# A change to a kernel

A Trainium2 kernel in Tile. Each change is traced through the code before it is run; then its result is given, and at the end why.

## The inputs

From the reference program:

~~~python
D_MODEL = 1024
BATCH = 1
SEQ = 1024
DEPTH = 2
MIX_WIDTH = D_MODEL
ATT_WIDTH = MIX_WIDTH // 2
FOURIER_WIDTH = MIX_WIDTH - ATT_WIDTH
N_HEADS = 8
HEAD_DIM = ATT_WIDTH // (2 * N_HEADS)
V_HEAD_DIM = 2 * HEAD_DIM
N_FGROUPS = 4
FGROUP_DIM = FOURIER_WIDTH // N_FGROUPS
IN_COLS = 3 * ATT_WIDTH + FOURIER_WIDTH
D_FF = ((8 * D_MODEL + 3 * 256 - 1) // (3 * 256)) * 256
Q_BLOCK = 128
LN_EPS = 1e-5
SUBLN_EPS = 1e-5
ALPHA = (2.0 * DEPTH) ** 0.25
BETA = (8.0 * DEPTH) ** -0.25
LAMBDA_STD = 0.1
kernel_name = 'hymba_diffattn_fnet_deepnorm_encoder'
_drawn_inputs = setup_inputs
def setup_inputs(seed: int = 0) -> dict:
    key = jax.random.key(seed)
    ks = jax.random.split(key, 16)
    f32 = jnp.float32
    nrm = lambda k, shape: jax.random.normal(k, shape, f32)
    return {
        'x': nrm(ks[0], (BATCH, SEQ, D_MODEL)),
        'ln_in_g': 1.0 + 0.01 * nrm(ks[1], (D_MODEL,)),
        'ln_in_b': 0.01 * nrm(ks[2], (D_MODEL,)),
        'w_in': nrm(ks[3], (DEPTH, D_MODEL, IN_COLS)) * D_MODEL ** -0.5,
        'lam_params': LAMBDA_STD * nrm(ks[4], (DEPTH, 4, HEAD_DIM)),
        'subln_g': 1.0 + 0.01 * nrm(ks[5], (DEPTH, V_HEAD_DIM)),
        'w_f': nrm(ks[6], (DEPTH, N_FGROUPS, FGROUP_DIM, FGROUP_DIM)) * FGROUP_DIM ** -0.5,
        'b_f': 0.01 * nrm(ks[7], (DEPTH, FOURIER_WIDTH)),
        'w_o': nrm(ks[8], (DEPTH, MIX_WIDTH, D_MODEL)) * (MIX_WIDTH ** -0.5 * BETA),
        'ln1_g': 1.0 + 0.01 * nrm(ks[9], (DEPTH, D_MODEL)),
        'ln1_b': 0.01 * nrm(ks[10], (DEPTH, D_MODEL)),
        'w_gu': nrm(ks[11], (DEPTH, D_MODEL, 2 * D_FF)) * D_MODEL ** -0.5,
        'w_down': nrm(ks[12], (DEPTH, D_FF, D_MODEL)) * (D_FF ** -0.5 * BETA),
        'ln2_g': 1.0 + 0.01 * nrm(ks[13], (DEPTH, D_MODEL)),
        'ln2_b': 0.01 * nrm(ks[14], (DEPTH, D_MODEL)),
    }
def setup_inputs(seed=0):
    import zlib
    import numpy as np
    out = dict(_drawn_inputs(seed))
    spreads = {}
    factors = {'ln_in_g': 4.741,
     'ln_in_b': 2.824,
     'lam_params': 4.736,
     'subln_g': 35.763,
     'b_f': 33.919,
     'ln1_g': 3.685,
     'ln1_b': 3.479,
     'ln2_g': 3.815,
     'ln2_b': 3.603}
    for name, (base, spread) in spreads.items():
        noise = np.random.default_rng([zlib.crc32(name.encode()), seed]).standard_normal(out[name].shape)
        drawn = base * np.exp(spread * noise) if base else spread * noise
        out[name] = __import__('jax').numpy.asarray(drawn.astype(out[name].dtype))
    for name, factor in factors.items():
        out[name] = (out[name] * factor).astype(out[name].dtype)
    return out
~~~

## The kernel

This version passes the check below.

~~~python
import itertools
import math
from contextlib import ExitStack
import numpy as np
import concourse.bass as bass
import concourse.tile as tile
from concourse import mybir
from concourse.masks import make_identity
from concourse._compat import with_exitstack
F32 = mybir.dt.float32
F16 = mybir.dt.float16
F32R = mybir.dt.float32r
AF = mybir.ActivationFunctionType
ALU = mybir.AluOpType
AX = mybir.AxisListType
P = 128
S = 1024
D = 1024
DEPTH = 2
NT = S // P
ND = D // P
ATT = 512
NH = 8
HD = 32
VD = 64
NG = 4
DFF = 2816
NF = DFF // P
QW = 2
TILES = [4, 5, 6, 7, 0, 1, 2, 3]
HOLD = 5
OFF = [(5, 4), (5, 4), (5, 4), (2, 1)]
GROUPS = [1] + [2] * 9 + [3]
LOOK = 4
ALPHA = (2.0 * DEPTH) ** 0.25
EPS = 1e-5
LAM_INIT = [0.8 - 0.6 * math.exp(-0.3 * l) for l in range(DEPTH)]
BIG = 3.0e38
def f32(t):
    return t.bitcast(F32)
@with_exitstack
def encoder(ctx: ExitStack, tc: tile.TileContext, x, ln_in_g, ln_in_b, w_in, lam_params, subln_g,
            w_f, b_f, w_o, ln1_g, ln1_b, w_gu, w_down, ln2_g, ln2_b, dist_c, dft_c, grp_c, qsc_c, out):
    nc = tc.nc
    sb = ctx.enter_context(tc.tile_pool(name="sb", bufs=1))
    ps = ctx.enter_context(tc.tile_pool(name="ps", bufs=1, space=bass.MemoryType.PSUM))
    dr = ctx.enter_context(tc.tile_pool(name="dr", bufs=1, space=bass.MemoryType.DRAM))
    BUFS = {"v": 8, "stk": 4, "stq": 4, "aT": 6, "E": 6, "raw": 4, "w": 2, "st": 2, "su": 2, "on": 3, "dist": 1, "ot": 1}
    cnt = [0]
    def nm(s):
        cnt[0] += 1
        return f"{s}_{cnt[0]}"
    swap = [0]
    def blk(tag, shape=(P, 1024), dt=F32):
        if tag == "s":
            swap[0] ^= 1
            tag = ("su", "st")[swap[0]]
        return sb.tile(list(shape), dt, tag=tag, name=nm(tag), bufs=BUFS[tag])
    def small(shape, tag, bufs, dt=F32):
        return sb.tile(list(shape), dt, tag=tag, name=nm(tag), bufs=bufs)
    alt = [0]
    def bank(tag=None):
        if tag is None:
            alt[0] ^= 1
            tag = ("mm", "tr")[alt[0]]
        return ps.tile([P, 512], F32, tag=tag, name=nm(tag), bufs=2)
    def dbank():
        return ps.tile([P, 1024], F32, tag="S", name=nm("S"), bufs=2)
    def load(o, i):
        nc.sync.dma_start(out=o, in_=i)
    ident = sb.tile([P, P], F32, tag="ident", name="ident")
    make_identity(nc, ident)
    zero = sb.tile([P, 2], F32, tag="zero", name="zero")
    nc.gpsimd.memset(zero, 0.0)
    mhalf = sb.tile([P, 1], F32, tag="mhalf", name="mhalf")
    nc.gpsimd.memset(mhalf, -0.5)
    qsc = sb.tile([P, NH // 2], F32, tag="qsc", name="qsc")
    load(qsc, qsc_c)
    bfT = sb.tile([P, DEPTH, NG], F32, tag="bfT", name="bfT")
    subg = sb.tile([P, DEPTH], F32, tag="subg", name="subg")
    nlam = sb.tile([P, DEPTH], F32, tag="nlam", name="nlam")
    lams = sb.tile([P, DEPTH, 2], F32, tag="lams", name="lams")
    hTh = sb.tile([P, ND, S], F32R, tag="hTh", name="hTh")
    hTl = sb.tile([P, ND, S], F32R, tag="hTl", name="hTl")
    h_dram = dr.tile([NT, P, D], F32, tag="h_dram", name="h_dram")
    u_dram = dr.tile([NG, P, S], F32, tag="u_dram", name="u_dram")
    a_dram = dr.tile([NH, P, ATT], F32, tag="a_dram", name="a_dram")
    def split(hi, lo, src, hi_eng, lo_eng):
        if hi_eng is nc.scalar:
            nc.scalar.copy(hi, src)
        else:
            hi_eng.tensor_copy(out=hi, in_=src)
        lo_eng.tensor_tensor(out=lo, in0=src, in1=f32(hi), op=ALU.subtract)
    def mm3(o, ah, al, bh, bl, start, stop):
        nc.tensor.matmul(o, ah, bh, start=start, stop=False)
        nc.tensor.matmul(o, ah, bl, start=False, stop=False)
        return nc.tensor.matmul(o, al, bh, start=False, stop=stop)
    def load_params():
        lamp = blk("raw", (P, DEPTH, 4 * HD))
        lamm = blk("raw", (P, DEPTH, 2, HD))
        for l in range(DEPTH):
            load(bfT[:, l, :], b_f[l].rearrange("(g p) -> p g", p=P))
            for half in range(2):
                load(subg[half * VD:(half + 1) * VD, l:l + 1], subln_g[l].rearrange("(d o) -> d o", o=1))
            load(lamp[:, l, :], lam_params[l].rearrange("a d -> (a d)").partition_broadcast(P))
        lv = lamp.rearrange("p l (a b d) -> p l a b d", a=2, b=2)
        for l in range(DEPTH):
            nc.vector.tensor_tensor(out=lamm[:, l], in0=lv[:, l, :, 0, :], in1=lv[:, l, :, 1, :], op=ALU.mult)
            nc.vector.tensor_reduce(out=lams[:, l, :], in_=lamm[:, l], op=ALU.add, axis=AX.X)
            nc.scalar.activation(lams[:, l, :], lams[:, l, :], AF.Exp)
            nc.vector.tensor_tensor(out=nlam[:, l:l + 1], in0=lams[:, l, 1:2], in1=lams[:, l, 0:1], op=ALU.subtract)
            nc.vector.tensor_scalar_add(nlam[:, l:l + 1], nlam[:, l:l + 1], -LAM_INIT[l])
            nc.vector.tensor_scalar_mul(subg[:, l:l + 1], subg[:, l:l + 1], 1.0 - LAM_INIT[l])
    def load_dist():
        dist = blk("dist", (P, 2048), F16)
        for c in range(4):
            t = blk("raw", (P, 480))
            load(t, dist_c[:, c * 480:(c + 1) * 480])
            nc.vector.tensor_copy(out=dist[:, c * 480:(c + 1) * 480], in_=t)
        return dist
    def load_ln(g, b):
        t = [blk("E"), blk("E")]
        load(t[0], g.partition_broadcast(P))
        load(t[1], b.partition_broadcast(P))
        return t
    def layer_norm(r, gb, eng=None):
        st = small([P, 2, 6], "bst", 4)
        for k in range(2):
            nc.vector.bn_stats(out=st[:, k, :], in_=r[:, k * 512:(k + 1) * 512])
        mv = small([P, 4], "bmv", 4)
        nc.vector.bn_aggr(out=mv[:, 0:2], in_=st)
        rs, nmr = mv[:, 2:3], mv[:, 3:4]
        nc.vector.tensor_scalar_add(rs, mv[:, 1:2], EPS)
        nc.gpsimd.tensor_tensor(out=rs, in0=rs, in1=mhalf, op=ALU.pow)
        nc.vector.scalar_tensor_tensor(out=nmr, in0=mv[:, 0:1], scalar=-1.0, in1=rs, op0=ALU.mult, op1=ALU.mult)
        nc.scalar.activation(r, r, AF.Identity, bias=nmr, scale=rs)
        nc.vector.tensor_tensor(out=r, in0=r, in1=gb[0], op=ALU.mult)
        (eng or nc.gpsimd).tensor_tensor(out=r, in0=r, in1=gb[1], op=ALU.add)
    def transpose_in(r, i):
        for half in range(2):
            pt = bank("tr").rearrange("p (a b) -> p a b", a=4)
            for j in range(4):
                c = (half * 4 + j) * P
                nc.tensor.transpose(pt[:, j, :], r[:, c:c + P], ident)
            hi = hTh[:, half * 4:half * 4 + 4, i * P:(i + 1) * P]
            lo = hTl[:, half * 4:half * 4 + 4, i * P:(i + 1) * P]
            split(hi, lo, pt, nc.scalar, nc.vector)
    VH = 256
    def load_v(l):
        ts = []
        for k in range(4):
            t = blk("E", (P, 2, 2, VH), F32R)
            raw = blk("raw", (P, 2, VH))
            load(raw, w_in[l, k * 256:(k + 1) * 256, 2 * ATT:2 * ATT + VH].rearrange("(a p) c -> p a c", p=P))
            split(t[:, 0], t[:, 1], raw, nc.scalar, nc.vector if k % 2 else nc.gpsimd)
            ts.append(t)
        return ts
    def proj_v(i, ws):
        o = bank()[:, 0:VH]
        sl = slice(i * P, (i + 1) * P)
        for dt in range(ND):
            w = ws[dt // 2]
            mm3(o, hTh[:, dt, sl], hTl[:, dt, sl], w[:, 0, dt % 2, :], w[:, 1, dt % 2, :], dt == 0, dt == ND - 1)
        t = blk("v", (P, 4, 4, VD), F32R)
        src = o.rearrange("p (a b d) -> p a b d", a=2, b=2)
        split(t[:, 0:2, 0::3, :], t[:, 0:2, 1:3, :], src, nc.scalar, nc.vector)
        return t
    def load_w128(l, c0, tag="w"):
        wh = blk(tag, (P, ND, P), F32R)
        wl = blk(tag, (P, ND, P), F32R)
        for part in range(2):
            raw = blk("raw", (P, 4, P))
            load(raw, w_in[l, part * 512:part * 512 + 512, c0:c0 + P].rearrange("(a p) c -> p a c", p=P))
            split(wh[:, part * 4:part * 4 + 4, :], wl[:, part * 4:part * 4 + 4, :], raw, nc.scalar, nc.gpsimd)
        return wh, wl
    def proj_t(wh, wl, half, o):
        sl = slice(half * 512, half * 512 + 512)
        for dt in range(ND):
            mm3(o, wh[:, dt, :], wl[:, dt, :], hTh[:, dt, sl], hTl[:, dt, sl], dt == 0, dt == ND - 1)
            if dt < ND - 1:
                yield
    def proj_qk(l, pair, stacks):
        srcs = []
        for qk in range(2):
            wh, wl = load_w128(l, qk * ATT + pair * P, "aT" if pair == 0 and qk else "w")
            hi = blk("s", (P, S), F32R)
            lo = blk("s", (P, S), F32R)
            for half in range(2):
                o = bank("mm")
                sl = slice(half * 512, half * 512 + 512)
                yield from proj_t(wh, wl, half, o)
                if qk == 0:
                    sc = qsc[:, pair:pair + 1]
                    nc.scalar.activation(hi[:, sl], o, AF.Copy, scale=sc)
                    nc.vector.scalar_tensor_tensor(out=lo[:, sl], in0=o, scalar=sc, in1=f32(hi[:, sl]),
                                                   op0=ALU.mult, op1=ALU.subtract)
                else:
                    split(hi[:, sl], lo[:, sl], o, nc.scalar, nc.vector)
                if half == 0 or qk == 0:
                    yield
            srcs.append((hi, hi, lo, lo) if qk == 0 else (hi, lo, hi, lo))
        for c in range(4):
            for qk in range(2):
                t = blk(("stk", "stq")[qk], (P, S), F32R)
                for j in range(4):
                    load(f32(t[j * HD:(j + 1) * HD, :]), f32(srcs[qk][j][c * HD:(c + 1) * HD, :]))
                stacks[qk].append(t)
        yield
    def proj_vt(l, pair, vs):
        wh, wl = load_w128(l, 2 * ATT + pair * P)
        for half in range(2):
            o = bank("mm")
            yield from proj_t(wh, wl, half, o)
            t = blk("raw", (P, 512))
            nc.scalar.copy(t, o)
            yield
            pt = bank("mm").rearrange("p (a b d) -> p a b d", a=4, b=2)
            for j in range(4):
                nc.tensor.transpose(pt[:, j], t[:, j * P:(j + 1) * P], ident)
            for j in range(4):
                v = vs[half * 4 + j]
                split(v[:, pair, 0::3, :], v[:, pair, 1:3, :], pt[:, j], nc.scalar, nc.vector)
    def proj_u(l, g):
        wh, wl = load_w128(l, 3 * ATT + g * P)
        for half in range(2):
            o = bank("mm")
            yield from proj_t(wh, wl, half, o)
            t = blk("raw", (P, 512))
            nc.scalar.copy(t, o)
            load(u_dram[g][:, half * 512:half * 512 + 512], t)
            yield
    anchor = [None]
    def step(gen):
        with tc.issue_after(anchor[0].ins):
            next(gen, None)
    def scores(blk_, c):
        h, qt, stacks = blk_["h"], blk_["qt"], blk_["stacks"]
        qs, ks = stacks[0][(h % 2) * 2 + c], stacks[1][(h % 2) * 2 + c]
        s = dbank()
        for half in range(2):
            anchor[0] = nc.tensor.matmul(s[:, half * 512:half * 512 + 512], qs[:, qt * P:qt * P + P],
                                         ks[:, half * 512:half * 512 + 512], start=True, stop=True)
        blk_["s"].append(s)
    def bias_min(blk_, c):
        h, qt, s = blk_["h"], blk_["qt"], blk_["s"][c]
        mn = small([P, 1], "mn", 8)
        e = blk("E")
        nc.vector.tensor_tensor_reduce(
            out=e, in0=s, in1=blk_["dist"][:, 896 - P * qt:896 - P * qt + S], op0=ALU.add, op1=ALU.min,
            scale=2.0 ** -(h + 1), scalar=BIG, accum_out=mn)
        blk_["mn"].append(mn)
        blk_["e"].append(e)
    def expo(blk_, c):
        if c == 0:
            blk_["z"] = small([P, 2], "z", 8)
        e = blk_["e"][c]
        nc.scalar.activation(e, e, AF.Exp, bias=blk_["mn"][c], scale=-1.0, accum_out=blk_["z"][:, c:c + 1])
    def combine(blk_):
        z, es, n = blk_["z"], blk_["e"], blk_["n"]
        rho = small([P, 1], "rho", 6)
        nc.vector.reciprocal(rho, z[:, 1:2])
        nc.vector.scalar_tensor_tensor(out=rho, in0=z[:, 0:1], scalar=nlam[:, blk_["l"]:blk_["l"] + 1], in1=rho,
                                       op0=ALU.mult, op1=ALU.mult)
        z2 = blk_["head"]["z2"][:, blk_["qt"]:blk_["qt"] + 1]
        nc.gpsimd.tensor_tensor(out=z2, in0=z[:, 0:1], in1=z[:, 0:1], op=ALU.mult)
        if n % OFF[n // 16][0] < OFF[n // 16][1]:
            nc.gpsimd.tensor_scalar(out=es[1], in0=es[1], scalar1=rho, scalar2=1.0, op0=ALU.mult, op1=ALU.mult)
            nc.gpsimd.tensor_tensor(out=es[0], in0=es[0], in1=es[1], op=ALU.add)
        else:
            nc.vector.scalar_tensor_tensor(out=es[0], in0=es[1], scalar=rho, in1=es[0], op0=ALU.mult, op1=ALU.add)
    def transpose_a(blk_, kh):
        pt = bank("tr").rearrange("p (a b) -> p a b", a=4)
        for j in range(4):
            c0 = (kh * 4 + j) * P
            anchor[0] = nc.tensor.transpose(pt[:, j, :], blk_["e"][0][:, c0:c0 + P], ident)
        blk_["pt"].append(pt)
    def evac_hi(blk_, kh):
        grp, qq = blk_["grp"], blk_["n"] % QW
        if qq == 0:
            grp["aT"].append([blk("aT", (P, 4, QW * P), F32R) for _ in range(2)])
        nc.scalar.copy(grp["aT"][kh][0][:, :, qq * P:qq * P + P], blk_["pt"][kh])
    def evac_lo(blk_, kh):
        qs = slice((blk_["n"] % QW) * P, (blk_["n"] % QW) * P + P)
        hi, lo = blk_["grp"]["aT"][kh]
        nc.vector.tensor_tensor(out=lo[:, :, qs], in0=blk_["pt"][kh], in1=f32(hi[:, :, qs]), op=ALU.subtract)
    def attn_v(blk_, kh):
        grp, h = blk_["grp"], blk_["h"]
        if kh == 0:
            grp["o"] = bank("mm")
        o = grp["o"][:, :QW * P]
        for kt in range(kh * 4, kh * 4 + 4):
            vt = blk_["vs"][kt].rearrange("p a b d -> p (a b d)")[:, h * P:(h + 1) * P]
            for part in range(2):
                nc.tensor.matmul(o, vt, grp["aT"][kh][part][:, kt % 4, :], start=(kt == 0 and part == 0),
                                 stop=(kt == NT - 1 and part == 1))
    def evac_o(blk_):
        grp = blk_["grp"]
        grp["ot"] = blk_["ot"][:, (blk_["n"] // QW) % 2, :]
        nc.scalar.copy(grp["ot"], grp["o"][:, :QW * P])
    def transpose_o(blk_):
        grp = blk_["grp"]
        grp["po"] = bank("mm").rearrange("p (a b) -> p a b", a=4)
        for qq in range(QW):
            nc.tensor.transpose(grp["po"][:, qq, :], grp["ot"][:, qq * P:qq * P + P], ident)
    def fold_o(blk_):
        pt, hd = blk_["grp"]["po"], blk_["head"]
        if "onat" not in hd:
            full = blk("on", (P, NT + 1, VD))
            hd["full"], hd["onat"] = full, full[:, 1:, :]
            if blk_["h"] == NH - 1:
                nc.gpsimd.memset(full[:, 0, :], 0.0)
        q0 = blk_["qt"] - (QW - 1)
        dst = hd["onat"][:, q0:q0 + QW, :]
        nc.scalar.copy(dst, pt[:, 0:QW, VD:2 * VD])
        nc.vector.tensor_tensor(out=dst, in0=pt[:, 0:QW, 0:VD], in1=dst, op=ALU.add)
    def norm_a(hd, q0, n):
        onat = hd["onat"][:, q0:q0 + n, :]
        sq = blk("on", (P, n, VD))
        nc.gpsimd.tensor_tensor(out=sq, in0=onat, in1=onat, op=ALU.mult)
        rs = small([P, n], "rs", 2)
        nc.vector.tensor_reduce(out=rs, in_=sq, op=ALU.add, axis=AX.X)
        nc.vector.tensor_scalar_mul(rs, rs, 1.0 / VD)
        nc.vector.scalar_tensor_tensor(out=rs, in0=hd["z2"][:, q0:q0 + n], scalar=EPS, in1=rs, op0=ALU.mult,
                                       op1=ALU.add)
        nc.gpsimd.tensor_tensor(out=rs, in0=rs, in1=mhalf.broadcast_to([P, n]), op=ALU.pow)
        nc.vector.tensor_tensor(out=onat, in0=onat, in1=rs.unsqueeze(2).broadcast_to([P, n, VD]), op=ALU.mult)
    def emit_half(l, h, hd, half):
        rows = slice((h % 2) * VD, (h % 2) * VD + VD)
        pt = bank("tr")
        for j in range(4):
            k = half * 4 + j
            if h % 2 == 0:
                nc.tensor.transpose(pt[rows, j * P:(j + 1) * P], hd["onat"][:, k, :], ident)
            else:
                win = hd["full"].rearrange("p k d -> p (k d)")[:, k * VD:(k + 2) * VD]
                nc.tensor.transpose(pt[:, j * P:(j + 1) * P], win, ident)
        g = subg[rows, l:l + 1]
        sl = slice(half * 512, half * 512 + 512)
        nc.scalar.activation(hTh[rows, h // 2, sl], pt[rows, :], AF.Copy, scale=g)
        nc.vector.scalar_tensor_tensor(out=hTl[rows, h // 2, sl], in0=pt[rows, :], scalar=g,
                                       in1=f32(hTh[rows, h // 2, sl]), op0=ALU.mult, op1=ALU.subtract)
    def reload(l, pair):
        g = subg[:, l:l + 1]
        for half in range(2):
            t = blk("raw", (P, 4, P))
            for b in range(2):
                src = a_dram[2 * pair + b].rearrange("p (q d) -> p q d", q=NT)
                load(t[:, :, b * VD:b * VD + VD], src[:, half * 4:half * 4 + 4, :])
            pt = bank("tr")
            for j in range(4):
                nc.tensor.transpose(pt[:, j * P:(j + 1) * P], t[:, j, :], ident)
            sl = slice(half * 512, half * 512 + 512)
            nc.scalar.activation(hTh[:, pair, sl], pt, AF.Copy, scale=g)
            nc.vector.scalar_tensor_tensor(out=hTl[:, pair, sl], in0=pt, scalar=g, in1=f32(hTh[:, pair, sl]),
                                           op0=ALU.mult, op1=ALU.subtract)
    def attention(l, vs, dist, first):
        stacks = [first] + [[[], []] for _ in range(3)]
        heads = [{} for _ in range(NH)]
        blocks = []
        ot = blk("ot", (P, 2, QW * P))
        n = 0
        for h in range(NH):
            for qt in range(NT):
                if qt % QW == 0:
                    grp = {"aT": []}
                blocks.append({"l": l, "h": h, "qt": qt, "n": n, "grp": grp, "vs": vs, "stacks": stacks[h // 2],
                               "head": heads[h], "dist": dist, "ot": ot, "s": [], "mn": [], "e": [], "pt": []})
                n += 1
        plan = [[proj_qk(l, 1, stacks[1]), proj_vt(l, 2, vs), proj_u(l, 0)],
                [proj_qk(l, 2, stacks[2]), proj_vt(l, 3, vs), proj_u(l, 1)],
                [proj_qk(l, 3, stacks[3]), proj_u(l, 2), proj_u(l, 3)],
                [fourier(l)]]
        hs = []
        up = Up(l, hs)
        wo = out_proj(l, hs, up)
        late = []
        gen = iter(())
        NB = len(blocks)
        def at(k, odd=False):
            return [blocks[k]] if 0 <= k < NB and (not odd or k % QW == QW - 1) else []
        for t in range(NB + 8):
            if t % 16 == 0:
                for _ in gen:
                    pass
                if t < NB:
                    gen = itertools.chain(*plan[t // 16])
                if t // 16 == 3:
                    gen = itertools.chain(gen, itertools.takewhile(lambda x: x != "loads", wo))
                if t // 16 == 4:
                    gen = itertools.takewhile(lambda x: x != "late", wo)
            if t < NB and t % NT == 0:
                heads[t // NT]["z2"] = small([P, NT], "z2", 3)
            for b in at(t):
                scores(b, 0)
            for b in at(t - 1):
                expo(b, 1)
            for b in at(t - 3):
                transpose_a(b, 0)
            for b in at(t):
                bias_min(b, 0)
            for b in at(t - 4, True):
                attn_v(b, 0)
            step(gen)
            for b in at(t - 3):
                evac_hi(b, 0)
                evac_lo(b, 0)
            for b in at(t):
                scores(b, 1)
                expo(b, 0)
            for b in at(t - 3):
                transpose_a(b, 1)
            for b in at(t):
                bias_min(b, 1)
            for b in at(t - 4, True):
                attn_v(b, 1)
            step(gen)
            for b in at(t - 5, True):
                transpose_o(b)
            for b in at(t - 3):
                evac_hi(b, 1)
                evac_lo(b, 1)
            for b in at(t - 4, True):
                evac_o(b)
            for b in at(t - 1):
                combine(b)
            step(gen)
            for b in at(t - 6, True):
                fold_o(b)
                h, qt, hd = b["h"], b["qt"], b["head"]
                if h >= NH - 2 and qt % 4 == 3:
                    norm_a(hd, qt - 3, 4)
                    late.append((h, hd, qt // 4))
                if h < NH - 2 and qt == NT - 1:
                    norm_a(hd, 0, NT)
                    load(a_dram[h].rearrange("p (q d) -> p q d", q=NT), hd["onat"])
            step(gen)
        for _ in gen:
            pass
        for h, hd, half in late:
            emit_half(l, h, hd, half)
        for _ in wo:
            pass
        return hs, up
    def fourier(l):
        raw = blk("s")
        load(raw, dft_c[:, 0:1024])
        split(hTh[:, 0, :], hTl[:, 0, :], raw, nc.scalar, nc.vector)
        raw = blk("s", (P, 768))
        load(raw, dft_c[:, 1024:1792])
        split(hTh[:, 1, 0:768], hTl[:, 1, 0:768], raw, nc.scalar, nc.vector)
        tab = [t[:, 0:2, :].rearrange("p a b -> p (a b)") for t in (hTh, hTl)]
        gt = blk("raw", (P, 3, P))
        load(gt, grp_c.rearrange("p (a c) -> p a c", a=3))
        wf = blk("raw", (P, NG, P))
        load(wf, w_f[l].rearrange("g k d -> k g d"))
        for j in range(3):
            o = bank("mm")
            nc.tensor.matmul(o, gt[:, j, :], wf.rearrange("p g d -> p (g d)"), start=True, stop=True)
            cs = slice((j % 2) * 512, (j % 2) * 512 + 512)
            split(hTh[:, 2 + j // 2, cs], hTl[:, 2 + j // 2, cs], o, nc.scalar, nc.vector)
            yield
        add, sub = ALU.add, ALU.subtract
        def tt(o, a, b, op):
            nc.gpsimd.tensor_tensor(out=o, in0=a, in1=b, op=op)
        def one(o, a):
            nc.gpsimd.tensor_copy(out=o, in_=a)
        mids = []
        for g in range(NG):
            u = blk("s")
            load(u, u_dram[g])
            s = blk("s", (P, 2, 512))
            tt(s[:, 0, :], u[:, 0:512], u[:, 512:1024], add)
            tt(s[:, 1, :], u[:, 0:512], u[:, 512:1024], sub)
            f = blk("s")
            up, um = s[:, 0, :], s[:, 1, :]
            tt(f[:, 1:256], um[:, 1:256], um[:, 257:512][:, ::-1], sub)
            one(f[:, 0:1], um[:, 0:1])
            tt(f[:, 256:511], um[:, 1:256], um[:, 257:512][:, ::-1], add)
            one(f[:, 511:512], um[:, 256:257])
            tt(f[:, 768:1024], up[:, 0:256], up[:, 256:512], add)
            v = u[:, 0:256]
            tt(v, up[:, 0:256], up[:, 256:512], sub)
            tt(f[:, 513:640], v[:, 1:128], v[:, 129:256][:, ::-1], sub)
            one(f[:, 512:513], v[:, 0:1])
            tt(f[:, 640:767], v[:, 1:128], v[:, 129:256][:, ::-1], add)
            one(f[:, 767:768], v[:, 128:129])
            lh, ll = blk("w", (P, 8, P), F32R), blk("w", (P, 8, P), F32R)
            for half in range(2):
                pt = bank("mm").rearrange("p (a b) -> p a b", a=4)
                for j in range(4):
                    c = (half * 4 + j) * P
                    nc.tensor.transpose(pt[:, j, :], f[:, c:c + P], ident)
                hs_ = slice(half * 4, half * 4 + 4)
                split(lh[:, hs_, :], ll[:, hs_, :], pt, nc.scalar, nc.vector)
                yield
            def dft(o, terms):
                for n, (k, c0, w) in enumerate(terms):
                    mm3(o, lh[:, k, :], ll[:, k, :], tab[0][:, c0:c0 + w], tab[1][:, c0:c0 + w], n == 0,
                        n == len(terms) - 1)
            fh, fl = blk("s", (P, 2, 512), F32R), blk("s", (P, 2, 512), F32R)
            o = bank("mm")
            dft(o[:, 0:256], [(0, 0, 256), (1, 256, 256)])
            yield
            dft(o[:, 256:512], [(2, 512, 256), (3, 768, 256)])
            yield
            split(fh[:, :, 0:256], fl[:, :, 0:256], o.rearrange("p (a b) -> p a b", a=2), nc.scalar, nc.vector)
            o = bank("mm").rearrange("p (a b c) -> p a b c", a=2, b=2)
            dft(o[:, 0, 0, :], [(4, 1024, 128)])
            dft(o[:, 1, 0, :], [(5, 1152, 128)])
            yield
            dft(o[:, :, 1, :], [(6, 1280, 256), (7, 1536, 256)])
            yield
            split(fh[:, :, 256:512].rearrange("p a (b c) -> p a b c", b=2),
                  fl[:, :, 256:512].rearrange("p a (b c) -> p a b c", b=2), o, nc.scalar, nc.vector)
            mid = small([P, 2, 2], "mid", 4, F32R)
            for part, t in enumerate((fh, fl)):
                nc.vector.tensor_copy(out=mid[:, part, :], in_=f32(t[:, 1, 384:385]).broadcast_to([P, 2]))
                nc.vector.tensor_copy(out=t[:, 1, 384:385], in_=zero[:, 0:1])
            A = [t[:, 2, g * P:(g + 1) * P] for t in (hTh, hTl)]
            nB = [t[:, 2, 512 + g * P:512 + (g + 1) * P] for t in (hTh, hTl)]
            Bp = [t[:, 3, g * P:(g + 1) * P] for t in (hTh, hTl)]
            mh, ml = hTh[:, 4 + g, :], hTl[:, 4 + g, :]
            bias = bfT[:, l, g:g + 1]
            def evac(view, src, psum=False, mh=mh, ml=ml, bias=bias):
                dh, dl = view(mh), view(ml)
                if psum:
                    nc.scalar.activation(dh, src, AF.Identity, bias=bias)
                    nc.vector.scalar_tensor_tensor(out=dl, in0=src, scalar=bias, in1=f32(dh), op0=ALU.add,
                                                   op1=ALU.subtract)
                else:
                    split(dh, dl, src, nc.scalar, nc.gpsimd)
            def q4(t, a, n, r):
                return t.rearrange("p (k r) -> p r k", r=4)[:, r, a:a + n]
            for rev in range(2):
                B = Bp if rev else nB
                ob = bank("mm")
                mm3(ob, A[0], A[1], fh[:, 0, :], fl[:, 0, :], True, False)
                yield
                mm3(ob, B[0], B[1], fh[:, 1, :], fl[:, 1, :], False, True)
                o = blk("raw", (P, 512))
                nc.scalar.activation(o, ob, AF.Identity, bias=bias)
                if not rev:
                    evac(lambda t: t[:, 0:512].rearrange("p (k e) -> p k e", e=2)[:, :, 1], o[:, 0:256])
                    evac(lambda t: q4(t, 0, 128, 2), o[:, 256:384])
                    evac(lambda t: q4(t, 0, 128, 0), o[:, 384:512])
                else:
                    evac(lambda t: t[:, 512:1024].rearrange("p (k e) -> p k e", e=2)[:, :, 1][:, ::-1], o[:, 0:256])
                    evac(lambda t: q4(t, 128, 128, 2)[:, ::-1], o[:, 256:384])
                    evac(lambda t: q4(t, 129, 127, 0)[:, ::-1], o[:, 385:512])
                yield
            mids.append((mid, A, evac))
        o = bank("mm")
        for g, (mid, A, evac) in enumerate(mids):
            mm3(o[:, 2 * g:2 * g + 2], A[0], A[1], mid[:, 0, :], mid[:, 1, :], True, True)
        for g, (mid, A, evac) in enumerate(mids):
            evac(lambda t: t[:, 512:513], o[:, 2 * g:2 * g + 1], True)
        yield
    def reloads(l):
        for pair in range(3):
            reload(l, pair)
            yield
    def out_proj(l, hs, up):
        ws = []
        order = [4, 5, 6, 7, 0, 1, 2, 3]
        gb = None
        for n, e in enumerate(order):
            if n == 5:
                yield "loads"
                gb = load_ln(ln1_g[l], ln1_b[l])
            tag = ("stk", "stk", "w", "s", "s", "stq", "stq", "aT")[n]
            wh, wl = blk(tag, (P, 1024), F32R), blk(tag, (P, 1024), F32R)
            for part in range(2):
                raw = blk("raw", (P, 512))
                cs = slice(part * 512, part * 512 + 512)
                load(raw, w_o[l, e * P:(e + 1) * P, cs])
                split(wh[:, cs], wl[:, cs], raw, nc.scalar, nc.gpsimd)
            ws.append((wh, wl))
        def part(i, o, ns):
            sl = slice(i * P, (i + 1) * P)
            for n in ns:
                e = order[n]
                for half in range(2):
                    cs = slice(half * 512, half * 512 + 512)
                    mm3(o[:, cs], hTh[:, e, sl], hTl[:, e, sl], ws[n][0][:, cs], ws[n][1][:, cs], n == 0, n == ND - 1)
                yield
        def close(i, o):
            r = blk("v")
            load(r, h_dram[i])
            nc.vector.scalar_tensor_tensor(out=r, in0=r, scalar=ALPHA, in1=o, op0=ALU.mult, op1=ALU.add)
            layer_norm(r, gb, nc.vector if i >= NT - 2 else None)
            hs.append(r)
            if i == 3:
                up.prepare()
            if i >= 2:
                up.operands(i - 2)
        os = [dbank(), dbank()]
        for i in range(2):
            yield from part(i, os[i], range(NG))
        yield from reloads(l)
        for i in range(2):
            yield from part(i, os[i], range(NG, ND - 1))
        yield "late"
        for i in range(2):
            for _ in part(i, os[i], [ND - 1]):
                pass
            close(i, os[i])
        for i in range(2, NT):
            o = dbank()
            for _ in part(i, o, range(ND)):
                pass
            close(i, o)
        up.operands(NT - 2)
        up.begin()
        for m in ORDER[:2]:
            up.product(0, m, None)
        for i in range(4, NT):
            if i == NT - 1:
                up.operands(i)
            up.sums(i, ((7, T1, T1),))
    H = 512
    T0, T1 = slice(0, H), slice(H, 2 * H)
    K0, K1 = slice(0, 4), slice(4, 8)
    ORDER = [2, 4, 5, 3, 6, 1, 7]
    LEFT = {1: ("00", "11", ALU.add), 2: ("01", "11", ALU.add), 3: ("00", None, None), 4: ("11", None, None),
            5: ("00", "10", ALU.add), 6: ("01", "00", ALU.subtract), 7: ("10", "11", ALU.subtract)}
    SUMS = {1: [("g0", 1), ("u1", 1)], 2: [("u0", 1), ("u1", -1)], 3: [("g1", 1), ("u1", 1)],
            4: [("g0", 1), ("u0", 1)], 5: [("g0", -1), ("g1", 1)], 6: [("u1", 1)], 7: [("g0", 1)]}
    class Up:
        def __init__(self, l, hs):
            self.l, self.hs = l, hs
            self.raw, self.left, self.open = {}, {}, set()
        def operand(self, src, hi, lo):
            pt = bank().rearrange("p (a b) -> p a b", a=4)
            for j in range(4):
                nc.tensor.transpose(pt[:, j, :], src[:, j * P:(j + 1) * P], ident)
            split(hi, lo, pt, nc.scalar, nc.vector)
        def prepare(self):
            t = blk("dist", (P, 2, H))
            self.temp, self.wraw = t[:, 0].rearrange("p (a b) -> p a b", a=4), [t[:, 1], blk("ot", (P, H))]
            self.load(0)
            for m in ORDER[:2]:
                self.produce(0, m, "aT")
            names = [(6, "E"), (6, "E"), (1, "aT"), (1, "aT"), (7, "E"), (7, "aT")]
            self.cross = {1: [], 6: [], 7: []}
            for m, tag in names:
                self.cross[m].append([blk(tag, (P, 2, H), F32R) for _ in range(2)])
        def begin(self):
            t = blk("su"), blk("su")
            self.sum = {"g0": t[0][:, T0], "u0": t[0][:, T1], "g1": t[1][:, T0], "u1": t[1][:, T1]}
        def right(self, m, kt):
            if m in self.cross:
                t = self.cross[m][kt // 2]
                return t[0][:, kt % 2, :], t[1][:, kt % 2, :]
            k, c = {2: (kt, T0), 4: (4 + kt, T0), 5: (4 + kt, T1), 3: (kt, T1)}[m]
            return hTh[:, k, c], hTl[:, k, c]
        def operands(self, i):
            r, sl = self.hs[i], slice(i * P, (i + 1) * P)
            first, second = (T0, T1) if i < 4 else (T1, T0)
            kf, ks = (K0, K1) if i < 4 else (K1, K0)
            self.operand(r[:, first], hTh[:, kf, sl], hTl[:, kf, sl])
            t = blk("raw", (P, H))
            nc.gpsimd.tensor_tensor(out=t, in0=r[:, second], in1=r[:, first], op=ALU.subtract)
            self.operand(t, hTh[:, ks, sl], hTl[:, ks, sl])
            if i < 4:
                return
            self.sums(i, ((6, T0, T0), (1, T0, T1)))
        def sums(self, i, what):
            r, q, cs = self.hs[i], self.hs[i - 4], slice((i - 4) * P, (i - 3) * P)
            for m, a, b in what:
                t = blk("raw" if m != 1 else "on", (P, H))
                (nc.vector if m == 1 else nc.gpsimd).tensor_tensor(out=t, in0=q[:, a], in1=r[:, b], op=ALU.add)
                pt = bank().rearrange("p (a b) -> p a b", a=4)
                for j in range(4):
                    nc.tensor.transpose(pt[:, j, :], t[:, j * P:(j + 1) * P], ident)
                for k in range(2):
                    hi, lo = self.cross[m][k]
                    split(hi[:, :, cs], lo[:, :, cs], pt[:, 2 * k:2 * k + 2, :], nc.scalar, nc.vector)
        def load(self, j):
            for name, tag in (("01", "on"), ("11", "raw"), ("00", "raw"), ("10", "on")):
                k, c = int(name[0]), int(name[1])
                t = blk(tag, (P, 4, P))
                c0 = c * DFF + j * P
                load(t, w_gu[self.l, k * H:k * H + H, c0:c0 + P].rearrange("(a p) c -> p a c", p=P))
                self.raw[j, name] = t
        def produce(self, j, m, tag="stk"):
            a, b, op = LEFT[m]
            t = blk(tag, (P, 2, 4, P), F32R)
            src = self.raw[j, a]
            if b is not None:
                if m in (2, 5):
                    src = self.temp
                nc.gpsimd.tensor_tensor(out=src, in0=self.raw[j, a], in1=self.raw[j, b], op=op)
            split(t[:, 0], t[:, 1], src, nc.scalar, nc.gpsimd)
            self.left[j, m] = t
        def product(self, j, m, acts):
            o = bank()
            t = self.left.pop((j, m))
            for kt in range(4):
                bh, bl = self.right(m, kt)
                anchor[0] = mm3(o, t[:, 0, kt, :], t[:, 1, kt, :], bh, bl, kt == 0, kt == 3)
            for name, sign in SUMS[m]:
                dst = self.sum[name]
                if name not in self.open:
                    self.open.add(name)
                    nc.scalar.activation(dst, o, AF.Copy, scale=float(sign))
                else:
                    nc.vector.tensor_tensor(out=dst, in0=dst, in1=o, op=ALU.add if sign > 0 else ALU.subtract)
            if m == 3:
                nc.scalar.activation(self.sum["g1"], self.sum["g1"], AF.Silu)
            if m == 7:
                nc.scalar.activation(self.sum["g0"], self.sum["g0"], AF.Silu)
                self.open = set()
            if m == 1:
                tag = ("stq", "stq", "st")[j % 3]
                acts[j] = blk(tag, (P, S), F32R), blk(tag, (P, S), F32R)
            if m in (1, 7):
                c, x = (T1, "1") if m == 1 else (T0, "0")
                g, u = self.sum["g" + x], self.sum["u" + x]
                nc.vector.tensor_tensor(out=u, in0=u, in1=g, op=ALU.mult)
                split(acts[j][0][:, c], acts[j][1][:, c], u, nc.scalar, nc.vector)
    def ffn(l, hs, up, finish, ahead):
        def load_down(group):
            wd = {}
            for half in range(2):
                for j in group:
                    t = blk("stk" if len(group) == 3 and (half or j == group[2]) else "w", (P, 2, H), F32R)
                    raw = up.wraw[len(wd) % 2]
                    load(raw, w_down[l, j * P:(j + 1) * P, half * H:half * H + H])
                    split(t[:, 0], t[:, 1], raw, nc.scalar, nc.vector)
                    wd[j, half] = t
            return wd
        def down(group, wd, first, order):
            for u, (i, half) in enumerate(order):
                sl = slice(i * P, (i + 1) * P)
                cs = slice(half * H, half * H + H)
                if u % 2 == 0:
                    pair = dbank()
                o = pair[:, (u % 2) * H:(u % 2) * H + H]
                for n, j in enumerate(group):
                    w = wd[j, half]
                    mm3(o, acts[j][0][:, sl], acts[j][1][:, sl], w[:, 0], w[:, 1], n == 0, n == len(group) - 1)
                if first:
                    nc.vector.scalar_tensor_tensor(out=hs[i][:, cs], in0=hs[i][:, cs], scalar=ALPHA, in1=o,
                                                   op0=ALU.mult, op1=ALU.add)
                else:
                    nc.vector.tensor_tensor(out=hs[i][:, cs], in0=o, in1=hs[i][:, cs], op=ALU.add)
                yield i, half
        seq = [(j, m) for j in range(NF) for m in ORDER]
        made = 2
        done, j, acts = [], 0, {}
        for n, size in enumerate(GROUPS):
            group = []
            if n > 0:
                units = down(done, wd, n == 1, [(i, half) for half in range(2) for i in range(NT)])
            ks = range(2, 7), range(8, 12)
            for k in range(size * len(ORDER)):
                jj, m = seq[(j * len(ORDER)) + k]
                pos = j * len(ORDER) + k
                if m == ORDER[2] and jj + 1 < NF:
                    up.load(jj + 1)
                while made < len(seq) and made < pos + LOOK:
                    up.produce(*seq[made])
                    made += 1
                if pos > 1:
                    up.product(jj, m, acts)
                if m == ORDER[-1]:
                    group.append(jj)
                for kk in ks:
                    if n > 0 and k in kk:
                        c = kk.index(k)
                        for _ in range((c + 1) * NT // len(kk) - c * NT // len(kk)):
                            step(units)
            wd = load_down(range(j, j + size))
            j += size
            done = group
        gb, extra = ahead()
        for i, half in down(done, wd, False, [(i, half) for i in TILES for half in range(2)]):
            if half:
                finish(i, hs[i], gb)
        return extra
    gb = load_ln(ln_in_g, ln_in_b)
    def enter(i, r):
        load(h_dram[i], r)
        transpose_in(r, i)
    for i in range(NT):
        r = blk("v")
        load(r, x[i * P:(i + 1) * P, :])
        layer_norm(r, gb)
        enter(i, r)
    load_params()
    dist = load_dist()
    wv = load_v(0)
    for l in range(DEPTH):
        order = TILES if l else list(range(NT))
        vs = {i: proj_v(i, wv) for i in order[:HOLD]}
        stacks = [[], []]
        for _ in proj_qk(l, 0, stacks):
            pass
        vs.update({i: proj_v(i, wv) for i in order[HOLD:]})
        hs, up = attention(l, vs, dist, stacks)
        def finish(i, r, gb, l=l, hs=hs):
            layer_norm(r, gb, nc.vector if i in (2, 3) else None)
            if l == DEPTH - 1:
                load(out[i * P:(i + 1) * P, :], r)
                return
            load(h_dram[i], r)
            n = TILES.index(i)
            for k in TILES[n - 2:n - 1] if n < NT - 1 else TILES[n - 2:]:
                transpose_in(hs[k], k)
        def ahead(l=l):
            gb = load_ln(ln2_g[l], ln2_b[l])
            return gb, (load_v(l + 1), load_dist()) if l + 1 < DEPTH else (None, None)
        wv, dist = ffn(l, hs, up, finish, ahead)
def _tables():
    p = np.arange(P)[:, None]
    xx = np.arange(1920)[None, :]
    dist = np.abs(p - (xx - 896)).astype(np.float32)
    def cs(fn, ns, ss):
        a = (np.asarray(ns, np.int64)[:, None] * np.asarray(ss, np.int64)[None, :]) % S
        return fn(2.0 * np.pi * a / S)
    def tiles(t):
        return [t[i:i + P] for i in range(0, len(t), P)]
    r2, r4 = np.arange(256), np.arange(P)
    ee = np.concatenate([cs(np.cos, r2, 4 * r4), cs(np.sin, r2, 4 * r4)], axis=1)
    ee[:, P] = np.where(r2 % 2, -1.0, 1.0)
    dft = np.concatenate(
        tiles(cs(np.cos, r2, 2 * r2 + 1)) + tiles(cs(np.sin, r2 + 1, 2 * r2 + 1))
        + [cs(np.cos, r4, 4 * r4 + 2), cs(np.sin, r4 + 1, 4 * r4 + 2)] + tiles(ee), axis=1).astype(np.float32)
    c = np.arange(P, dtype=np.int64)
    a = 2.0 * np.pi * ((c[:, None] * c[None, :]) % P) / P
    sc = 1.0 / math.sqrt(P * S)
    grp = np.concatenate([np.cos(a) * sc, -np.sin(a) * sc, np.sin(a) * sc], axis=1).astype(np.float32)
    head = np.arange(P)[:, None] // VD + 2 * np.arange(NH // 2)[None, :]
    qsc = (-(HD ** -0.5) * 2.0 ** (head + 1)).astype(np.float32)
    return {"dist_c": dist, "dft_c": dft, "grp_c": grp, "qsc_c": qsc}
_INS = ["x", "ln_in_g", "ln_in_b", "w_in", "lam_params", "subln_g", "w_f", "b_f", "w_o", "ln1_g", "ln1_b",
        "w_gu", "w_down", "ln2_g", "ln2_b"]
def kernel(**inputs):
    import concourse.bacc as bacc
    from concourse.bass_utils import run_bass_kernel_spmd
    nc = bacc.Bacc("TRN2", target_bir_lowering=False, num_devices=1, dynamic_dma_scratch_size=1024)
    arrays, args = {}, []
    for name in _INS:
        a = np.ascontiguousarray(inputs[name])
        if name == "x":
            a = a.reshape(S, D)
        arrays[f"in_{name}"] = a
        args.append(nc.dram_tensor(f"in_{name}", a.shape, mybir.dt.from_np(a.dtype), kind="ExternalInput").ap())
    for name, a in _tables().items():
        arrays[f"in_{name}"] = a
        args.append(nc.dram_tensor(f"in_{name}", a.shape, mybir.dt.from_np(a.dtype), kind="ExternalInput").ap())
    args.append(nc.dram_tensor("out_0", (S, D), F32, kind="ExternalOutput").ap())
    with tile.TileContext(nc, schedule_with_timeline_sim=True) as tc:
        encoder(tc, *args)
    r = run_bass_kernel_spmd(nc, [arrays], core_ids=[0])
    return np.ascontiguousarray(r.results[0]["out_0"]).reshape(1, S, D)
~~~

## The check

Each version is built for the chip and then run in the instruction-level simulator with its race detector on. The run must end, and the outputs must be finite and agree with the reference within bounds. A version can fail by a data race, a semaphore race, a deadlock, NaN or inf, wrong values, a read of memory that it has not written, or a refusal by the build. The simulator fills memory that was never written with NaN and refuses most reads of bytes that still belong to an earlier tile. Tile gives a tile its slot at its first write; tiles of one tag take their slots in the order in which the code first writes them, while other ready work may be reordered; a deadlock over slots is found when the kernel is built.

## Change 1, to the kernel above

~~~diff
--- before.py
+++ after.py
@@ -31,6 +31,18 @@
 HOLD = 5
 OFF = [(5, 4), (5, 4), (5, 4), (2, 1)]
 GROUPS = [1] + [2] * 9 + [3]
+FIRST, LAST = GROUPS[0], NF - GROUPS[-1]
+UNITS1 = [0, 0, 1, 2, 1, 2, 2, 0, 2, 2, 2, 2, 0, 0]
+UNITS = [2] * 14
+EA, EB = True, True
+PLAN = {("2", 0): ["L1"], ("2", 1): ["R1"], ("2", 2): ["S1v"], ("2", 3): ["T1v"],
+        ("1", 0): ["S3v", "S2v", "T2v"], ("1", 1): ["L6", "R6"],
+        ("6", 0): ["T3", "L7"], ("6", 1): ["R7"], ("6", 2): ["T4"],
+        ("7", 0): ["L4"], ("7", 1): ["R4"],
+        ("4", 0): ["L5"], ("4", 1): ["R5"], ("4", 2): ["S4"],
+        ("5", 0): ["L3"], ("5", 1): ["R3"],
+        ("3", 0): ["L2"], ("3", 1): ["R2"]}
+AHEAD = {("2", i) for i in range(4)}
 LOOK = 4
 ALPHA = (2.0 * DEPTH) ** 0.25
 EPS = 1e-5
@@ -91,10 +103,10 @@
         else:
             hi_eng.tensor_copy(out=hi, in_=src)
         lo_eng.tensor_tensor(out=lo, in0=src, in1=f32(hi), op=ALU.subtract)
-    def mm3(o, ah, al, bh, bl, start, stop):
-        nc.tensor.matmul(o, ah, bh, start=start, stop=False)
-        nc.tensor.matmul(o, ah, bl, start=False, stop=False)
-        return nc.tensor.matmul(o, al, bh, start=False, stop=stop)
+    def mm3(o, ah, al, bh, bl, start, stop, more=False):
+        nc.tensor.matmul(o, ah, bh, start=start, stop=False, skip_group_check=more)
+        nc.tensor.matmul(o, ah, bl, start=False, stop=False, skip_group_check=more)
+        return nc.tensor.matmul(o, al, bh, start=False, stop=stop, skip_group_check=more)
     def load_params():
         lamp = blk("raw", (P, DEPTH, 4 * HD))
         lamm = blk("raw", (P, DEPTH, 2, HD))
@@ -710,14 +722,101 @@
             if m == 7:
                 nc.scalar.activation(self.sum["g0"], self.sum["g0"], AF.Silu)
                 self.open = set()
+            if m not in (1, 7):
+                return
+            c, x = (T1, "1") if m == 1 else (T0, "0")
+            g, u = self.sum["g" + x], self.sum["u" + x]
+            if FIRST <= j < LAST:
+                nc.vector.tensor_tensor(out=self.place(j, x), in0=u, in1=g, op=ALU.mult)
+                return
             if m == 1:
-                tag = ("stq", "stq", "st")[j % 3]
+                tag = "stq" if LAST <= j < NF - 1 else "st"
                 acts[j] = blk(tag, (P, S), F32R), blk(tag, (P, S), F32R)
-            if m in (1, 7):
-                c, x = (T1, "1") if m == 1 else (T0, "0")
-                g, u = self.sum["g" + x], self.sum["u" + x]
-                nc.vector.tensor_tensor(out=u, in0=u, in1=g, op=ALU.mult)
-                split(acts[j][0][:, c], acts[j][1][:, c], u, nc.scalar, nc.vector)
+            nc.vector.tensor_tensor(out=u, in0=u, in1=g, op=ALU.mult)
+            split(acts[j][0][:, c], acts[j][1][:, c], u, nc.scalar, nc.vector)
+        def raws(self):
+            q = [blk("stq") for _ in range(4)]
+            self.A = {"21": q[0][:, T0], "22": q[1][:, T0], "S": q[2][:, T0], "11": q[3][:, T0], "12": q[3][:, T1]}
+            self.B = {"12": q[0][:, T1], "T": q[1][:, T1], "11": q[2][:, T1], "21": self.wraw[0], "22": self.wraw[1]}
+        def slot(self, n, name):
+            if n % 2 and name in ("11", "22"):
+                name = "22" if name == "11" else "11"
+            return self.A[name]
+        def place(self, j, x):
+            n, c = (j - FIRST) // 2, (j - FIRST) % 2
+            return self.slot(n, str(int(x) + 1) + str(c + 1))
+    CHAIN = [("1", "11"), ("6", "12"), ("7", "22"), ("4", "21"), ("5", "22"), ("3", "12"), ("2", "11")]
+    def down7(l, hs, up, pairs):
+        B = up.B
+        def fetch(n, name):
+            if n < len(pairs):
+                j, c = pairs[n] + int(name[0]) - 1, int(name[1]) - 1
+                load(B[name], w_down[l, j * P:(j + 1) * P, c * H:c * H + H])
+        def comb(o, a, b, op, eng=None):
+            (eng or nc.gpsimd).tensor_tensor(out=o, in0=a, in1=b, op=op)
+        add, sub = ALU.add, ALU.subtract
+        operands = {}
+        LEFT7 = {"1": "11", "6": "11", "7": "21", "4": "22", "5": "S", "3": "11", "2": "12"}
+        RIGHT7 = {"1": "11", "6": "T", "7": "12", "4": "T", "5": "11", "3": "22", "2": "21"}
+        DONE7 = {"7": "12", "5": "11", "3": "22", "2": "21"}
+        def left(n, p):
+            t = blk("st", (P, 2, H), F32R)
+            split(t[:, 0], t[:, 1], up.slot(n, LEFT7[p]), nc.scalar, nc.vector if EA else nc.gpsimd)
+            operands[n, p, 0] = t
+        def right(n, p):
+            t = blk("w", (P, 2, H), F32R)
+            split(t[:, 0], t[:, 1], B[RIGHT7[p]], nc.scalar, nc.vector if EB else nc.gpsimd)
+            operands[n, p, 1] = t
+            if p in DONE7:
+                fetch(n + 1, DONE7[p])
+        def sums(n, what):
+            A = {k: up.slot(n, k) for k in up.A}
+            for name, eng in what:
+                if name == "S1v":
+                    comb(A["S"], A["21"], A["22"], add, eng)
+                if name == "S2v":
+                    comb(A["11"], A["S"], A["11"], sub, eng)
+                if name == "S3v":
+                    comb(A["21"], A["11"], A["21"], sub, eng)
+                if name == "S4":
+                    comb(A["11"], A["12"], A["11"], sub, eng)
+                if name == "T1v":
+                    comb(B["11"], B["12"], B["11"], sub, eng)
+                if name == "T2v":
+                    comb(B["T"], B["22"], B["11"], sub, eng)
+                if name == "T3":
+                    comb(B["12"], B["22"], B["12"], sub, eng)
+                if name == "T4":
+                    comb(B["T"], B["21"], B["T"], sub, eng)
+        seq = [(n, p, c) for n in range(len(pairs)) for p, c in CHAIN]
+        NEXT = {a[0]: b[0] for a, b in zip(CHAIN, CHAIN[1:] + CHAIN[:1])}
+        def act(n, p, i):
+            for op in PLAN.get((p, i), ()):
+                m = n + 1 if (p, i) in AHEAD else n
+                if m >= len(pairs):
+                    continue
+                if op[0] == "L":
+                    left(m, op[1])
+                elif op[0] == "R":
+                    right(m, op[1])
+                else:
+                    sums(m, ((op[:2], nc.vector if op[2:] == "v" else nc.gpsimd),))
+        for i in range(4):
+            act(-1, "2", i)
+        for t, (n, p, c) in enumerate(seq):
+            for i in range(4):
+                if p in "152" and i % 2 == 0:
+                    if i == 0:
+                        os = []
+                    os.append(dbank())
+                at, bt = operands[n, p, 0], operands[n, p, 1]
+                o = os[i // 2][:, (i % 2) * H:(i % 2) * H + H]
+                sl = slice(i * P, (i + 1) * P)
+                mm3(o, at[:, 0, sl], at[:, 1, sl], bt[:, 0], bt[:, 1], p in "152", True, p not in "152")
+                dst = hs[i + (4 if c[0] == "2" else 0)][:, T0 if c[1] == "1" else T1]
+                nc.vector.tensor_tensor(out=dst, in0=o, in1=dst, op=ALU.add)
+                act(n, p, i)
+                yield
     def ffn(l, hs, up, finish, ahead):
         def load_down(group):
             wd = {}
@@ -747,12 +846,13 @@
                 yield i, half
         seq = [(j, m) for j in range(NF) for m in ORDER]
         made = 2
-        done, j, acts = [], 0, {}
+        j, acts = 0, {}
+        up.raws()
         for n, size in enumerate(GROUPS):
-            group = []
-            if n > 0:
-                units = down(done, wd, n == 1, [(i, half) for half in range(2) for i in range(NT)])
-            ks = range(2, 7), range(8, 12)
+            if n == 1:
+                units = down([0], wd, True, [(i, half) for half in range(2) for i in range(NT)])
+            elif n == 2:
+                units = down7(l, hs, up, list(range(FIRST, LAST, 2)))
             for k in range(size * len(ORDER)):
                 jj, m = seq[(j * len(ORDER)) + k]
                 pos = j * len(ORDER) + k
@@ -763,16 +863,16 @@
                     made += 1
                 if pos > 1:
                     up.product(jj, m, acts)
-                if m == ORDER[-1]:
-                    group.append(jj)
-                for kk in ks:
-                    if n > 0 and k in kk:
-                        c = kk.index(k)
-                        for _ in range((c + 1) * NT // len(kk) - c * NT // len(kk)):
-                            step(units)
-            wd = load_down(range(j, j + size))
+                for _ in range(0 if n == 0 else UNITS1[k] if n == 1 else UNITS[k] if k < len(UNITS) else 0):
+                    step(units)
+            if n == 0:
+                wd = load_down([0])
+                for name in ("11", "12", "21", "22"):
+                    load(up.B[name], w_down[l, (FIRST + int(name[0]) - 1) * P:(FIRST + int(name[0])) * P,
+                                            (int(name[1]) - 1) * H:int(name[1]) * H])
             j += size
-            done = group
+        done = list(range(LAST, NF))
+        wd = load_down(done)
         gb, extra = ahead()
         for i, half in down(done, wd, False, [(i, half) for i in TILES for half in range(2)]):
             if half:
~~~

### Trace

1. Hunks in order.
 - Constants: `FIRST = 1`, `LAST = 22 - 3 = 19`, the step counts `UNITS1` and `UNITS`, and `PLAN`/`AHEAD`.
 - `mm3` gains `more`, passed as `skip_group_check`.
 - `product`: for `FIRST <= j < LAST` it writes `u*g` into a view from `place`. Otherwise acts go to tag "stq" (j = 19, 20) or "st" (j = 0, 21).
 - `raws` holds four "stq" tiles and both `wraw` buffers. `slot`/`place` name them.
 - `down7` forms seven products per pair, with left operands on tag "st", right operands on "w" and sums on PSUM tag "S".
 - `ffn`: new stepping, four initial weight loads, and `load_down` only for group [0] and the last group.

2. Algebra. The code forms S = A21+A22, A21 ← A11−A21 and A11 ← S−A11. Is A11 overwritten before it is needed? `("1", 0): ["S3v", "S2v", "T2v"]` runs S3 first, so both are right.
 - S4: A11 ← A12−S2. T1: B11 ← B12−B11. T2: T ← B22−T1. T3: B12 ← B22−B12. T4: T ← B21−T, the negative of Winograd's T4.
 - The PSUM chain 1→6→7→4 holds P1, P1+P6, +P7, −P4, added to C11, C12, C22, C21. Then 5 goes to C22, 5+3 to C12 and 2 to C11.
 - So C11 = P1+P2, C12 = P1+P6+P5+P3, C21 = P1+P6+P7−P4 and C22 = P1+P6+P7+P5. These are the correct products.

3. Trip counts. Pairs are 1, 3, …, 17, nine of them, at 28 yields each: 252.
 - Groups 2 to 9 give 8×28 = 224 steps. Group 10 has 21 values of k, but `UNITS` covers 14: 28 more. The total is 252, and each yield follows its work.
 - `UNITS1` sums to 0+0+1+2+1+2+2+0+2+2+2+2+0+0 = 16, all of `down([0])`. The `ALPHA` scaling of `hs` therefore precedes every plain add.

4. Does a new A overwrite an old A still needed? Within a group, before the product at k, units 0..2k−1 have been emitted. `ORDER` puts m=1 at k=5 and 12, and m=7 at k=6 and 13.
 - k=5 writes A21(n+1). The old A21 is last read by L7 at unit 4.
 - k=6 writes A11(n+1), which `slot` sends to the buffer of A22(n). That is last read by L4 at unit 8, with 0..11 emitted.
 - k=12 writes A22(n+1) into the buffer of A11(n), last read by L3 at unit 16.
 - k=13 writes A12(n+1). L2 was unit 20.
 - In the other direction, L1(n+1) is at unit 24, after k=12, and A11 was written at k=6. S1v at unit 26 needs A21 and A22, written at k=5 and 12. S3 and S4 come later still. All program orders hold, and Tile orders the accesses.

5. The first trip: `act(-1, "2", i)` gives m=0, and pair 0's four A blocks were written in group 1. The B blocks were loaded at the end of group 0 into `up.B`, after `load_down([0])` read `wraw`. The last trip has m=9, returned by `if m >= len(pairs): continue`.

6. B reloads. R7 fetches 12 at unit 5, after T3. R5 fetches 11 at unit 13, after T2 used T1. R3 fetches 22 at unit 17, with T3 at unit 4. R2 fetches 21 at unit 21, with T4 at unit 6. The next readers are R1' at unit 25 (11), T1v at 27 (12, 11), T2v at the next 0 (22) and T4 at the next 6 (21). `T` is rewritten at unit 0 after R4 at 9, and T4 at unit 6 follows R6 at unit 1. No half of a "stq" tile is read before its writer.

7. Slots on "st" and "w", two each. Could a third live tile close a cycle?
 - Right: R6 at unit 1 joins R1. R7 at unit 5 needs R1, whose last matmul is unit 3. R1' at 25 needs R3, done at unit 23.
 - Left: L7 at unit 4 needs L1, done at 3. L1' at 24 needs L3, done at 23.
 - L1 of pair 0 needs `acts[0]`'s slot, freed by `down([0])` in group 1. The first two rights need its `wd` tiles, freed likewise. `acts[21]` is written at k=19, after unit 27. Each wait points backwards.

8. Slots on "stq". `acts[19]` wants two at k=5 of group 10 (units 0..9 emitted). q[0] holds A21 and B12: last reads L7 at unit 4 and R7 at unit 5. q[1] holds A22 (pair 8 is even, so no swap) and T: L4 at unit 8 and R4 at unit 9. Both end just in time. `acts[20]` at k=12 wants q[2] (S at unit 12, B11 at 13) and q[3] (A11 at 16, A12 at 20), with 0..23 emitted. q[0]'s slot could be granted before q[1]'s, but that makes no cycle.

9. PSUM. `os` opens two `dbank()` tiles at p = 1, 5, 2. Each o is one whole 2 KiB bank, [128, 512] fp32. Does continuing after `stop=True` lose the sum? The Trainium skill's PSUM page states that `last_mm` has no effect and that a matmul without `first_mm` adds where the bit is set, and it permits a synchronised read in mid-accumulation. The first write for p=1 sets all 512 columns, nothing else writes that bank, and 6, 7 and 4 add. The VectorE read between is ordered by Tile as a same-bank pair. At p=5, i=0 the old `os[0]` had its last read at p=4, i=1. Banks: 2+2+2×2 = 8, as before.

10. Legality. `skip_group_check` is an argument whose definition is not printed. The adds have one PSUM input. GpSimd sums touch SBUF only. Left slices `i*P` with i<4 stay within H = 512. In-place sums have exact overlap, and the views are F32 written into F32R by `split`. Tag sizes stay at 4 KiB at most, so SBUF does not grow.

11. Anchors and tails. `mm3` still returns its last matmul, so `step` has an earlier anchor. The final `load_down(done)` makes two "w" and four "stk" tiles, after all `down7` users of "w". `ahead()` then takes "dist" after `wraw[0]`'s last read.

12. Accuracy. Winograd adds a few terms of like size, and the hi/lo split with three products in `mm3` keeps near-fp32 products, so a modest loss is expected.

13. Weighing. No certain fault appears. The riskiest access is `acts[19]` reusing q[1] at k=5, closed by `("7", 1): ["R4"]` at unit 9. The other is accumulation past `stop`, closed by `p in "152"` as the start flag. The residue is the treatment of `skip_group_check` and the tolerance. The forecast is a pass.

Verdict before the run: it passes the check (chance of passing: 84 in 100).

### Result

The version read memory that it had not written, or went out of bounds.

~~~text
RuntimeError: Attempt to read data for sbuf tensor stq_1318_6352 (id: 881) accessed memory that's potentially conflicting with
  - stq_1170_5305 (line 70, id: 791)
~~~

## Trying a fix

The message says that a read of `stq_1318` met bytes still held by the earlier `stq_1170`. Counting names puts 1318 at likely `q[1]` of `raws`, whose second half is `B["T"]`, and 1170 at an "stq" tile of `out_proj`. `T` is written first by "T2v", planned at `("1", 0)`. But `act` passes `op[:2]`, so `sums` receives "T2" and compares it with "T2v": no branch matches. "S1v", "S2v", "S3v" and "T1v" drop out the same way; only "S4", "T3" and "T4" match. `R6` at `("1", 1)` then splits an unwritten `T`. A repair must make the passed names equal the compared ones for all five. Passing the whole `op` does so in one line, and leaves the three unsuffixed names and the engine choice alone.

~~~diff
--- before.py
+++ after.py
@@ -801,5 +801,5 @@
                     right(m, op[1])
                 else:
-                    sums(m, ((op[:2], nc.vector if op[2:] == "v" else nc.gpsimd),))
+                    sums(m, ((op, nc.vector if op[2:] == "v" else nc.gpsimd),))
         for i in range(4):
             act(-1, "2", i)
~~~

All eight planned sums now match a branch, so `T` is written at unit 0 before `R6` at unit 1, and `S` at "S1v" before `L5`. The seven products then have Winograd's operands. No tile or space is added. The risks are what the early stop hid: accumulation past `stop`, slots of "st" and "stq" with the five vector sums now present, and the tolerance. Their program orders hold, so a pass is likely. Chance of passing: 86 in 100.

The patched version passed the check.

The run confirms that the eight sums run in time and that the read of unwritten bytes is gone; the four products added after a `stop=True` (6, 7 and 4 after 1, and 3 after 5) and the slot order also passed with them. It does not identify `stq_1318` as `q[1]`, which rests on a count of names, and the patched version was not run on a chip. The patch cures the fault, adds no ordering of its own and gives up nothing of the change.

## Why change 1 failed

The rule that decides the case is the check's own: most reads of bytes that still belong to an earlier tile are refused. Writing one half of a "stq" tile does not make its other half readable.

Before the change no such gap existed. `product` wrote each pair of `acts` tiles through `split`, half by half, and `down` read them only afterwards; no plan string decided whether their writers ran.

A chip would be harmed (not run): by the code, products would use stale bytes and unsummed operands.

The trace in hindsight. Step 2 went wrong first: it quoted `("1", 0): ["S3v", "S2v", "T2v"]` and assumed that the branch of that name runs. No step carried a plan string through the slice in `act` into the tests in `sums`, though the printed diff holds both.

Later steps inherit it. Step 4 counts S1v at unit 26 and S3 as executed. Step 6 says "`T` is rewritten at unit 0" and "No half of a "stq" tile is read before its writer", and it names T1v and T2v among the next readers of the reloaded blocks. Step 13's "No certain fault appears" is therefore false.

Step 2's conclusion that the products are correct held only for the intended algebra; in the patched version, where the sums run, the outputs agree within bounds. The trip counts in step 3 recount correctly: 16 and 252.

To carry over. When a change drives its work from a table of strings, carry each kind of entry through the slicing into the comparisons and confirm that a branch is taken, before crediting that entry as the writer of a buffer.
